# A change to a kernel

A Trainium2 kernel in Tile. Each change is traced through the code before it is run; then its result is given, and at the end why.

## The inputs

From the reference program:

~~~python
D_MODEL = 1024
BATCH = 1
SEQ = 1024
DEPTH = 1
D_MIX = D_MODEL
SB_HEAD_DIM = 64
SB_WIDTH = D_MIX // 2
SB_HEADS = SB_WIDTH // SB_HEAD_DIM
GDN_HEAD_DIM = 128
GDN_WIDTH = D_MIX - SB_WIDTH
GDN_HEADS = GDN_WIDTH // GDN_HEAD_DIM
CONV_WIDTH = 4
CHUNK = 64
BLOCK_Q = 128
EPS = 1e-6
IN_SPLITS = (SB_WIDTH, SB_WIDTH, SB_WIDTH, SB_WIDTH,
             GDN_WIDTH, GDN_WIDTH, GDN_WIDTH, GDN_WIDTH,
             GDN_HEADS, GDN_HEADS)
D_IN = sum(IN_SPLITS)
kernel_name = "hybrid_stickbreak_gated_deltanet_block"
_drawn_inputs = setup_inputs
def setup_inputs(seed: int = 0) -> dict:
    key = jax.random.key(seed)
    ks = jax.random.split(key, 10)
    f32 = jnp.float32
    x = jax.random.normal(ks[0], (BATCH, SEQ, D_MODEL), f32)
    norm1_w = 1.0 + 0.02 * jax.random.normal(ks[1], (DEPTH, D_MODEL), f32)
    w_in = jax.random.normal(ks[2], (DEPTH, D_MODEL, D_IN), f32) * D_MODEL ** -0.5
    sb_norm_w = 1.0 + 0.02 * jax.random.normal(ks[3], (DEPTH, SB_HEAD_DIM), f32)
    gdn_conv_w = jax.random.normal(ks[4], (DEPTH, CONV_WIDTH, 3 * GDN_WIDTH), f32) * CONV_WIDTH ** -0.5
    gdn_A_log = jnp.log(jax.random.uniform(ks[5], (DEPTH, GDN_HEADS), f32, 1.0, 16.0))
    dt = jnp.exp(jax.random.uniform(ks[6], (DEPTH, GDN_HEADS), f32, float(np.log(1e-3)), float(np.log(1e-1))))
    gdn_dt_bias = dt + jnp.log(-jnp.expm1(-dt))
    gdn_norm_w = 1.0 + 0.02 * jax.random.normal(ks[7], (DEPTH, GDN_HEAD_DIM), f32)
    w_out = jax.random.normal(ks[8], (DEPTH, D_MIX, D_MODEL), f32) * D_MIX ** -0.5
    final_norm_w = 1.0 + 0.02 * jax.random.normal(ks[9], (D_MODEL,), f32)
    return {"x": x, "norm1_w": norm1_w, "w_in": w_in, "sb_norm_w": sb_norm_w,
            "gdn_conv_w": gdn_conv_w, "gdn_A_log": gdn_A_log, "gdn_dt_bias": gdn_dt_bias,
            "gdn_norm_w": gdn_norm_w, "w_out": w_out, "final_norm_w": final_norm_w}
def setup_inputs(seed=0):
    import zlib
    import numpy as np
    out = dict(_drawn_inputs(seed))
    spreads = {}
    factors = {'norm1_w': 3.154, 'sb_norm_w': 6.45, 'gdn_norm_w': 7.69, 'final_norm_w': 2.846}
    for name, (base, spread) in spreads.items():
        noise = np.random.default_rng([zlib.crc32(name.encode()), seed]).standard_normal(out[name].shape)
        drawn = base * np.exp(spread * noise) if base else spread * noise
        out[name] = __import__('jax').numpy.asarray(drawn.astype(out[name].dtype))
    for name, factor in factors.items():
        out[name] = (out[name] * factor).astype(out[name].dtype)
    return out
~~~

## The kernel

This version passes the check below. Parts that the changes do not touch are left out, as marked.

~~~python
import heapq
from contextlib import ExitStack
import numpy as np
import concourse.bass as bass
import concourse.tile as tile
from concourse import mybir
from concourse.masks import make_identity
F32 = mybir.dt.float32
F32R = mybir.dt.float32r
I32 = mybir.dt.int32
AF = mybir.ActivationFunctionType
ALU = mybir.AluOpType
AX = mybir.AxisListType
P = 128
T = 1024
D = 1024
NB = T // P
NK = D // P
SBH = 8
SBD = 64
GH = 4
EPS = 1e-6
ORDER = "G0 v1 k0 G1 k1 G2 k2 G3 k3 z4 z5 z6 z7 z0 z1 z2 z3".split()
LOADS = "k0 k1 x0 k2 x1 x2 k3 x3 x4 k4 x5 k5 x6 x7 k6 k7 c0 c1 c2 c3 s c4 c5 c6 c7".split()
WINDOWS = 3
OUT_WEIGHTS, DELTA, WEIGHTS, BANK, WINDOW, OUTPUT, RESULT, DECAYS = -1, 0, 2, 5, 10, 12, 20, 25
SAME = 130
HOPS = {"A": 145, "G": 75, "P": 197, "V": 130, "S": 900}
TO_PE = 70
SLACK = 450
GAP = "gap"
PORT = 60
def _rsqrt(V, pool, y, a, n, tag):
    u = pool.tile([P, n], F32, tag=tag, name=tag) if pool else tag
    V.tensor_scalar(y.bitcast(I32), a.bitcast(I32), -0.5, float(0x5F3759DF), ALU.mult, ALU.add)
    for _ in range(3):
        V.scalar_tensor_tensor(u, y, -0.5, y, ALU.mult, ALU.mult)
        V.tensor_tensor(u, u, a, ALU.mult)
        r = V.scalar_tensor_tensor(y, u, 1.5, y, ALU.add, ALU.mult)
    return r
class Op:
    def __init__(self, eng, ins, cost, prio, seq, table):
        self.eng, self.ins, self.cost, self.prio, self.seq, self.table = eng, ins, cost, prio, seq, table
        self.waits, self.ready, self.end, self.users, self.followers, self.begun = 0, 0.0, None, [], [], False
        self.port = self.late = False
class Region:
    def __init__(self, shape, space, before):
        self.free = int(np.prod(shape[1:]))
        self.space = space
        n = 1 if space == bass.MemoryType.PSUM else 4 * self.free if space == "SB" else -(-self.free * shape[0] // 16)
        self.writer = np.full(n, -1, np.int64)
        self.mark = np.zeros(n, bool)
        self.reads, self.ops, self.before, self.prev, self.open = [], [], before, None, False
# ... lines 54 to 69 left out
    def idle(self, now):
        return not self.open and all(o.end is not None and o.end <= now for o in self.ops)
class Pool:
    def __init__(self, ck, pool, space="SB", before=()):
        self.ck, self.pool, self.space, self.before = ck, pool, space, list(before)
        self.slots, self.all, self.last = {}, [], {}
    def tile(self, shape, dtype, name, tag=None, bufs=1):
        if tag is None:
            t = self.pool.tile(shape, dtype, name=name)
        else:
            t = self.pool.tile(shape, dtype, tag=tag, bufs=bufs, name=name)
        key = tag or name
        slots = self.slots.setdefault(key, [])
        before = list(self.before)
        if len(slots) == bufs:
            old = next((r for r in slots if r.idle(self.ck.now)), None) or next(r for r in slots if not r.open)
            slots.remove(old)
            before += old.ops
        r = Region(shape, self.space, before)
        r.prev = self.last.get(key)
        self.last[key] = r
        slots.append(r)
        self.all.append(r)
        self.ck.regions[t.tensor.name] = r
        return t
    def room(self, tag, bufs):
        slots = self.slots.get(tag, ())
        return len(slots) < bufs or any(r.idle(self.ck.now) for r in slots)
    def ops(self):
        return [o for r in self.all for o in r.ops]
class Fixed:
    def __init__(self, ck, nc, places):
        self.ck, self.nc, self.count = ck, nc, 0
        self.slots, self.at = {}, {}
        for tag, (size, bufs) in places.items():
            at = -(-nc.sbuf_base // 32) * 32
            nc.alloc_sbuf_tensor(f"fixed_{tag}", [P, size * bufs // 4], F32)
            self.slots[tag] = [(at + size * n, None) for n in range(bufs)]
    def tile(self, shape, dtype, name, tag):
        slots = self.slots[tag]
        at, old = next((s for s in slots if s[1] is None or s[1].idle(self.ck.now)), slots[0])
        slots.remove((at, old))
        r = Region(shape, "SB", old.ops if old else ())
        r.prev = old
        slots.append((at, r))
        return self.place(shape, dtype, name, at, r)
    def room(self, tag):
        return any(r is None or r.idle(self.ck.now) for _, r in self.slots[tag])
    def place(self, shape, dtype, name, at, r):
        self.count += 1
        t = self.nc.alloc_sbuf_tensor_at(f"{name}f{self.count}", shape, dtype, offset=at).ap()
        self.at[t.tensor.name] = at
        self.ck.regions[t.tensor.name] = r
        return t
    def words(self, t, name):
        n = t.tensor.name
        return self.place(list(t.shape), F32R, name, self.at[n], self.ck.regions[n])
class Model:
    def __init__(self, engines):
        self.now, self.events, self.seq = 0.0, [], 0
        self.regions = {}
        self.heads = {e: [] for e in "VAGS"}
        self.busy = {e: False for e in "VAGS"}
        self.order = {e: [] for e in "VAGS"}
        self.pe, self.pe_busy, self.pe_began, self.table, self.dma = [], False, 0.0, None, 0.0
        self.prio, self.pe_rows = 0, 128
        self.held = {"V": 0.0, "G": 0.0}
        for e, real in engines.items():
            setattr(self, e, Recorder(self, e, real))
    def hold(self, *tiles):
        for t in tiles:
            self.regions[t.tensor.name].open = True
    def free(self, *tiles):
        for t in tiles:
            self.regions[t.tensor.name].open = False
    def at(self, t, f, *args):
        self.seq += 1
        heapq.heappush(self.events, (t, self.seq, f, args))
    def advance(self):
        t, _, f, args = heapq.heappop(self.events)
        self.now = max(self.now, t)
        f(*args)
# ... lines 152 to 212 left out
    def hop(self, d, op):
        return SAME if d.eng == op.eng != "S" else HOPS[d.eng] + (TO_PE if op.eng == "P" else 0)
    def begin(self, op):
        op.begun = True
        for u in op.followers:
            self.wake(u, self.now)
    def wake(self, u, t):
        u.waits -= 1
        u.ready = max(u.ready, t)
        if not u.waits:
            if u.eng != "P":
                self.at(max(self.now, u.ready), self.arrive, u)
            elif u is self.pe[0]:
                self.pull()
    def finish(self, op):
        op.end = self.now
        for u in op.users:
            self.wake(u, op.end + self.hop(op, u))
        self.at(op.end + HOPS[op.eng] + TO_PE + SLACK, lambda: None)
    def arrive(self, op):
        if op.late:
            op.late = False
            return
        heapq.heappush(self.heads[op.eng], (op.prio, op.seq, op))
        if not self.busy[op.eng]:
            self.start(op.eng)
# ... lines 239 to 259 left out
    def done(self, op):
        self.busy[op.eng] = False
        if op.eng != "S":
            self.finish(op)
        self.start(op.eng)
    def pull(self):
        if self.pe and not self.pe_busy and not self.pe[0].waits:
            op = self.pe[0]
            self.pe_busy = True
            self.begin(op)
            at = max(self.now, op.ready, self.pe_began + op.load)
            self.pe_began = at
            if op.rows != self.pe_rows:
                at += 150
                self.pe_rows = op.rows
            self.at(at + op.cost, self.pe_done)
    def pe_done(self):
        op = self.pe.pop(0)
        self.pe_busy = False
        self.finish(op)
        self.pull()
def rows(ap):
    return next(n for n in (32, 64, 128) if ap.shape[0] <= n)
class Recorder:
    def __init__(self, model, eng, real):
        self.model, self.eng, self.real = model, eng, real
# ... lines 286 to 302 left out
def shares(eng, name, outs, inputs):
    n = sum(ap.space != bass.MemoryType.PSUM and np.prod(ap.shape[1:]) > 1 for ap in inputs)
    if eng == "V" and name in ("tensor_scalar", "tensor_copy") and outs[0].space != bass.MemoryType.PSUM and outs[0].shape[-1] % 2 == 0:
        n += 1
    return eng == "G" and n > 0 or eng == "V" and n > 1
def contiguous(ap):
    n = 1
    for s, m in ap.ap[::-1][:-1] if ap.space != bass.MemoryType.DRAM else ap.ap[::-1]:
        if s != n and m > 1:
            break
        n *= m
    return 4 * n
# ... lines 315 to 345 left out
    def __init__(self, gen, prio, other):
        self.gen, self.prio, self.other = gen, prio, other
        self.waits, self.gate, self.gap = [], None, False
    def ready(self, ck):
        if self.gate and not self.gate():
            return False
        return all(o.end is not None and o.end + HOPS[o.eng] + TO_PE + SLACK <= ck.now for o in self.waits)
def interleave(ck, room, streams):
    while streams:
        now = []
        if not ck.pe:
            free = room()
            now = [s for s in streams if (free or s.prio >= 100) and s.ready(ck)]
        if not now:
            if not ck.events:
                raise RuntimeError("streams wait for each other")
            ck.advance()
            continue
        s = min(now, key=lambda q: (q.gap, q.prio))
        for q in streams:
            q.gap = False
        s.gate, s.waits = None, []
        ck.prio = s.other
        try:
            r = next(s.gen)
        except StopIteration:
            streams.remove(s)
            continue
        if callable(r):
            s.gate = r
        elif r == GAP:
            s.gap = True
        elif isinstance(r, Stream):
            streams.append(r)
        elif r is not None:
            s.waits = r if isinstance(r, list) else [r]
    while ck.events:
        ck.advance()
def block(tc, xT_d, x_d, n1_d, wE_d, wQ_d, wC_d, conv_d, alog_d, dtb_d, mixw_d, wo_d, fnw_d, out_d):
    nc = tc.nc
    ck = Model({"V": nc.vector, "A": nc.scalar, "G": nc.gpsimd, "P": nc.tensor, "S": nc.sync})
    V, A, G, TE, S = ck.V, ck.A, ck.G, ck.P, ck.S
    with ExitStack() as top:
        top.enter_context(tc.manual_schedule(engines={mybir.EngineType.PE}))
        def open_pool(name, space="SB", ctx=top, before=(), **kw):
            if space != "SB":
                kw["space"] = getattr(bass.MemoryType, space)
            return Pool(ck, ctx.enter_context(tc.tile_pool(name=name, bufs=1, **kw)), space, before)
# ... lines 394 to 397 left out
        def pst(tag, bufs):
            return ps.tile([P, 512], F32, tag=tag, bufs=bufs, name=tag)
# ... lines 400 to 403 left out
        stepr = cst.tile([P, 512], F32R, name="step")
# ... lines 405 to 407 left out
        conv = cst.tile([P, 12, 4], F32, name="conv")
        mixw = cst.tile([P, NK], F32, name="mixw")
        rstd = cst.tile([P, NB], F32, name="rstd")
        rs8 = cst.tile([P, NB], F32, name="rs8")
        ns8 = cst.tile([P, NB], F32, name="ns8")
        half = cst.tile([P, SBH], F32, name="half")
        V.memset(half, -0.5)
        root = cst.tile([P, 4], F32, name="root")
        V.memset(root, 0.5)
        def rsqrt(y, a, n):
            return G.tensor_tensor(y, a, half[:, 0:n], ALU.pow)
        eye = fx.tile([P, P], F32, "eye", "sg0")
# ... lines 420 to 422 left out
        rsg = cst.tile([P, GH, NB], F32, name="rsg")
        gsc = {n: cst.tile([P, GH, NB], F32, name=n) for n in ("beta", "cum", "eg", "neg", "egl", "kd")}
        qk_s = dr.tile([8, 2, P, T], F32R, name="qk_s")
        v_s = dr.tile([NB, P, SBH, 2, SBD], F32R, name="v_s")
        gate_s = dr.tile([NK, P, T], F32, name="gate_s")
        g_s = dr.tile([GH, 3, P, T], F32, name="g_s")
        o_s = dr.tile([NB, P, 512], F32, name="o_s")
        og_s = dr.tile([NB, P, GH, P], F32, name="og_s")
        rs_s = dr.tile([NB, P], F32, name="rs_s")
        cum_s = dr.tile([2, GH, NB, P], F32, name="cum_s")
        dt_s = dr.tile([GH, 2, P, 4, P], F32, name="dt_s")
        xd0 = dr.tile([16, 16], F32, name="xd0")
        xds = [dr.tile([32 * 1024 + 528], F32, name=f"xd{i}") for i in range(2)]
        at_ = open_pool("att", side="right")
        proj_ctx = top.enter_context(ExitStack())
        pr = open_pool("pr", side="right")
        px = open_pool("px", ctx=proj_ctx, side="right")
        xh = px.tile([P, NK, T], F32R, name="xh")
        xl = px.tile([P, NK, T], F32R, name="xl")
        s0_ctx = top.enter_context(ExitStack())
        s0 = open_pool("s0", ctx=s0_ctx)
        n1 = s0.tile([P, 24], F32, name="n1")[:, 0:NK]
        rbc = s0.tile([P, T], F32, name="rbc")
        def turned(tp, parts):
            ck.hold(tp)
            for u, a in enumerate(parts):
                if a.dtype == F32R:
                    TE.transpose(tp[:, u * P:(u + 1) * P].bitcast(F32R), a, idr)
                else:
                    TE.transpose(tp[:, u * P:(u + 1) * P], a, ident)
            ck.free(tp)
            yield from ()
        class Columns:
            def __init__(self, e):
                self.e, self.raw, self.hl = e, [], []
            def load(self):
                ck.prio, prio = WEIGHTS, ck.prio
                for u in range(2):
                    r = pr.tile([P, 512], F32, tag="wer", bufs=2, name="wer")
                    S.dma_start(r, wE_d[self.e, :, u * 512:u * 512 + 512])
                    self.raw.append(r)
                ck.prio = prio
            def split(self):
                ck.prio, prio = WEIGHTS, ck.prio
                r = self.raw[len(self.hl)]
                h = pr.tile([P, 4, P], F32R, tag="weh", bufs=3, name="weh")
                l = pr.tile([P, 4, P], F32R, tag="wel", bufs=3, name="wel")
                hf = h.rearrange("p k e -> p (k e)")
                A.activation(hf, r, AF.Copy)
                G.tensor_tensor(l.rearrange("p k e -> p (k e)"), r, hf.bitcast(F32), ALU.subtract)
                self.hl.append((h, l))
                ck.prio = prio
        def mm3(out, lh, ll, rh, rl, start, stop):
            TE.matmul(out, lh, rh, start=start, stop=False)
            TE.matmul(out, lh, rl, start=False, stop=False)
            TE.matmul(out, ll, rh, start=False, stop=stop)
        def later(op, first):
            if not first.begun:
                first.followers.append(op)
                op.late = op.late or not op.waits
                op.waits += 1
        def q_evac(pt, i, half):
            hs = slice(half * 512, (half + 1) * 512)
            j = 2 * i + half
            apart = j in (1, 3, 5)
            if apart:
                pool, tags, bufs = ((at_, ("ah", "al"), 2), (pr, ("kt", "kt"), 2))[j % 4 // 2]
                hi, lo = [pool.tile([P, 512], F32R, tag=tag, bufs=bufs, name="xq") for tag in tags]
            else:
                t = s0.tile([P, 2, 512], F32R, tag="xr", bufs=5, name="xq")
                hi, lo = t[:, 0, :], t[:, 1, :]
            A.activation(hi, pt, AF.Copy)
            V.tensor_tensor(lo, pt, hi.bitcast(F32), ALU.subtract)
            ck.prio, prio = 1, ck.prio
            if apart:
                later(S.dma_start(qk_s[i, 0, :, hs].bitcast(F32), hi.bitcast(F32)), scale)
                later(S.dma_start(qk_s[i, 1, :, hs].bitcast(F32), lo.bitcast(F32)), scale)
            else:
                later(S.dma_start(qk_s[i, :, :, hs].rearrange("a p t -> p a t").bitcast(F32), t.bitcast(F32)), scale)
            ck.prio = prio
        chl = []
        for tag, bufs in (("kh", 1), ("kl", 1), ("q2", 1), ("v2a", 1), ("sg2", 1), ("cc", 2), ("cc", 2), ("sg3", 1)):
            if tag[0] == "s":
                chl.append(fx.tile([P, 2, 520], F32R, "chl", tag))
            else:
                t = at_.tile([P, 1040 + (48 if tag == "kl" else 0)], F32R, tag=tag, bufs=bufs, name="chl")
                chl.append(t[:, 0:1040].rearrange("p (a e) -> p a e", a=2))
        sm = fx.tile([P, 768], F32, "sm", "sg1")
# ... lines 511 to 518 left out
        nc.scalar.dma_start(n1, n1_d)
        A.activation(rs8, half, AF.Copy)
        for _ in range(7):
            TE.matmul(qp[7][:, 0:P], ident, ident, start=True, stop=True)
        raw, loads = [], {}
        for k in range(NK):
            w = s0.tile([P, 512], F32, tag="wcr", bufs=6, name="wq")
            wh = s0.tile([P, 512], F32R, tag="wqh", bufs=2, name="wqh")
            wl = s0.tile([P, 512], F32R, tag="wql", bufs=2, name="wql")
            xr = fx.tile([P, T], F32, f"xr{k}", "kq") if k < 4 else s0.tile([P, T], F32, name=f"xr{k}")
            raw.append(xr)
            lows = []
            for part, u, n in (("w", 0, 1), ("x", 0, 1)) if k else (("x", 0, 2), ("w", 0, 2), ("w", 1, 2), ("x", 1, 2)):
                size = (T if part == "x" else 512) // n
                es = slice(u * size, (u + 1) * size)
                if part == "w":
# ... lines 535 to 537 left out
                    else:
                        A.activation(wh[:, es], w[:, es], AF.Copy)
                    lows.append(V.tensor_tensor(wl[:, es], w[:, es], wh[:, es].bitcast(F32), ALU.subtract))
                else:
                    dma = S.dma_start(xr[:, es], xT_d[k * P:(k + 1) * P, es])
                    A.activation(xh[:, k, es], xr[:, es], AF.Copy, scale=n1[:, k:k + 1])
                    split = [xr[:, es], n1[:, k:k + 1], xh[:, k, es].bitcast(F32), ALU.mult, ALU.subtract]
                    if k or u:
                        V.scalar_tensor_tensor(xl[:, k, es], *split)
# ... lines 547 to 559 left out
            for pair in ((0, 2), (4, 6), (1, 3), (5, 7)):
                for a, (lw, rx) in enumerate(((wh, xh), (wl, xh), (wh, xl))):
                    for j in pair:
                        TE.matmul(qp[j], lw[:, (j // 2) * P:(j // 2) * P + P], rx[:, 0, (j % 2) * 512:(j % 2) * 512 + 512], start=a == 0, stop=False)
        ck.prio = 0.2
        for b in range(NB):
            xr = s0.tile([P, T], F32, tag="xr", bufs=5, name="xr")
            loads[f"x{b}"] = [S.dma_start(xr, x_d[b * P:(b + 1) * P, :])]
            A.activation(xr, xr, AF.Square, accum_out=ssx[:, b:b + 1])
        ck.prio = -0.5
        V.tensor_scalar(ssx, ssx, 1.0 / D, EPS, ALU.mult, ALU.add)
        _rsqrt(V, None, rstd, ssx, NB, ux)
        V.tensor_copy(rcol[:, 0:NB], rstd)
# ... lines 573 to 576 left out
        ck.prio = 0.4
        for b in range(NB):
            wc = s0.tile([P, 520], F32, tag="wcr", bufs=6, name="wcr")
            loads[f"c{b}"] = [S.dma_start(wc, wC_d[:, b, :])]
            A.activation(chl[b][:, 0, :], wc, AF.Copy)
            (V if b < 2 else G).tensor_tensor(chl[b][:, 1, :], wc, chl[b][:, 0, :].bitcast(F32), ALU.subtract)
        loads["s"] = [scale]
# ... lines 584 to 586 left out
        ck.prio = 0.6
# ... lines 588 to 591 left out
        ck.prio = 0.3
        for j in range(8):
            q_evac(qp[j], j // 2, j % 2)
        ck.prio = 3
# ... lines 596 to 599 left out
        ck.prio = 0
        def first(f, *args, bank=BANK, **kw):
            ck.prio, prio = bank, ck.prio
            f(*args, **kw)
            ck.prio = prio
        def v_evac(pt, b, col, h0, scale):
            src = pt[:, col:col + 256].rearrange("p (h d) -> p h d", d=SBD)
            v2 = at_.tile([P, 4, 2, SBD], F32R, tag=("al", "ah")[b % 2], bufs=2, name="v2e")
            A.activation(v2[:, :, 0, :], src, AF.Copy, scale=scale)
            V.scalar_tensor_tensor(v2[:, :, 1, :], src, scale, v2[:, :, 0, :].bitcast(F32), ALU.mult, ALU.subtract)
            S.dma_start(v_s[b, :, h0:h0 + 4, :, :].bitcast(F32), v2.bitcast(F32))
        early = Columns(8)
        early.load()
        early.split()
        early.split()
        vp = [pp(), pp(), pz(), pc(), pz(), pz(), pz(), po()]
        for k0 in range(0, NK, 2):
# ... lines 617 to 620 left out
            for k in (k0, k0 + 1):
                A.activation(xh[:, k, :], raw[k], AF.Copy)
                V.tensor_tensor(xl[:, k, :], raw[k], xh[:, k, :].bitcast(F32), ALU.subtract)
        for b in range(NB):
# ... lines 625 to 629 left out
        ck.prio = 3
# ... lines 631 to 633 left out
        ck.prio = 0
        s0_ctx.close()
        gdn_ctx = top.enter_context(ExitStack())
        gd = open_pool("gd", ctx=gdn_ctx, before=s0.ops())
        xinv = gd.tile([P, 8, P], F32, name="xinv")
        xs = gd.tile([P, 8, 16], F32, name="xs")
        G.memset(xinv, 0.0)
        flags = {}
        gst = {}
        busy = {"w0": 0, "w1": 0, "w2": 0, "w3": 0, "T": 0, "al": 0, "po": 0}
        def values():
            for b in range(NB):
                yield lambda: ps.room("pp", 2)
                bs = slice(b * P, (b + 1) * P)
                pt = pp()
                for k in range(NK):
                    mm3(pt[:, 0:256], xh[:, k, bs], xl[:, k, bs], chl[k][:, 0, 264:520], chl[k][:, 1, 264:520], k == 0, k == NK - 1)
                    if k % 2 and k < NK - 1:
                        yield
                v_evac(pt, b, 0, 4, 1.0)
                yield
            flags["v1"] = True
        def decays(me):
            n32 = GH * NB
            V.tensor_tensor(xg, ga[:, :, 4:8].rearrange("p c h -> p h c"), dtb.unsqueeze(2).to_broadcast([P, GH, NB]), ALU.add)
            V.scalar_tensor_tensor(ab, xg, -1.0, xg, ALU.mult, ALU.max)
            A.activation(ug, ab, AF.Exp, scale=-1.0)
            A.activation(ea, alog, AF.Exp)
            V.tensor_scalar(y1, ug, 2.0, None, ALU.add)
            V.reciprocal(y1, y1)
            V.tensor_tensor(y1, y1, ug, ALU.mult)
            V.tensor_tensor(y2, y1, y1, ALU.mult)
            V.tensor_scalar(hn, y2, 1.0 / 17.0, 1.0 / 15.0, ALU.mult, ALU.add)
            for c in (13.0, 11.0, 9.0, 7.0, 5.0, 3.0, 1.0):
                V.tensor_tensor(hn, hn, y2, ALU.mult)
                V.tensor_scalar(hn, hn, 1.0 / c, None, ALU.add)
            V.tensor_tensor(hn, hn, y1, ALU.mult)
            V.tensor_scalar(xg, xg, 0.0, None, ALU.max)
            V.scalar_tensor_tensor(hn, hn, 2.0, xg, ALU.mult, ALU.add)
            r = V.scalar_tensor_tensor(hn, hn, -1.0, ea.unsqueeze(2).to_broadcast([P, GH, NB]), ALU.mult, ALU.mult)
            hf = hn.rearrange("p h c -> p (h c)")
            yield r
            gp = pz()
            TE.matmul(gp[:, 0:n32], triu, hf, start=True, stop=True)
            TE.matmul(gp[:, n32:2 * n32], ones, hf, start=True, stop=True)
            cum = gsc["cum"]
            fl = lambda t: t.rearrange("p h c -> p (h c)")
# ... lines 681 to 688 left out
            ct = pz()
            TE.transpose(ct[0:n32, 0:P], fl(cum), ident)
            TE.transpose(ct[0:n32, P:2 * P], fl(gsc["eg"]), ident)
            cs = at_.tile([P, 2 * P], F32, tag="al", bufs=2, name="cs")
            V.tensor_copy(cs[0:n32], ct[0:n32, 0:2 * P])
            S.dma_start(cum_s.rearrange("a h c j -> (h c) a j"), cs[0:n32].rearrange("p (a j) -> p a j", a=2))
            yield
            me.other = DECAYS
            for h in range(GH):
                for g in range(2):
                    hc = slice(4 * g, 4 * g + 4)
                    dt = gd.tile([P, 4, P], F32, tag=("kn", "at", "nkv")[(2 * h + g) % 3], bufs=4, name="dt")
# ... lines 701 to 709 left out
        def k_evac(i):
            def evac(pt, half):
                hs = slice(half * 512, (half + 1) * 512)
                hi = pr.tile([P, 512], F32R, tag="sqh", bufs=1, name="sqh")
                first(A.activation, hi, pt, AF.Copy)
                lo = pr.tile([P, 512], F32R, tag="kt", bufs=2, name="kt")
                first(V.tensor_tensor, lo, pt, hi.bitcast(F32), ALU.subtract)
                S.dma_start(qk_s[4 + i, 0, :, hs].bitcast(F32), hi.bitcast(F32))
                return S.dma_start(qk_s[4 + i, 1, :, hs].bitcast(F32), lo.bitcast(F32))
            return evac
        def z_evac(i):
            bank = OUT_WEIGHTS if i == 3 else BANK
            def evac(pt, half):
                hs = slice(half * 512, (half + 1) * 512)
                zs = pr.tile([P, 512], F32, tag="sqh", bufs=1, name="zs")
                first(A.activation, zs, pt, AF.Sigmoid, bank=bank)
                zt = pr.tile([P, 512], F32, tag="kt", bufs=2, name="zt")
                first(V.tensor_tensor, zt, pt, zs, ALU.mult, bank=bank)
                return S.dma_start(gate_s[i, :, hs], zt)
            return evac
        def g_evac(h, kind):
            wv = conv[:, 4 * kind + h, :]
            last = []
            def evac(pt, half):
                pre = gd.tile([P, 515], F32, tag="pre", bufs=2, name="pre")
                if half == 0:
                    V.memset(pre[:, 0:3], 0.0)
                else:
                    A.activation(pre[:, 0:3], last[0][:, 512:515], AF.Copy)
                last.append(pre)
                first(A.activation, pre[:, 3:515], pt, AF.Copy)
                ac = pr.tile([P, 512], F32, tag="kt", bufs=2, name="ac")
                first(A.activation, pt, pre[:, 0:512], AF.Copy, scale=wv[:, 0:1])
                for i in range(1, 4):
                    first(V.scalar_tensor_tensor, ac if i == 3 else pt, pre[:, i:i + 512], wv[:, i:i + 1], pt, ALU.mult, ALU.add)
                sg = pre[:, 0:512]
                A.activation(sg, ac, AF.Sigmoid)
# ... lines 747 to 749 left out
        def projections():
# ... lines 751 to 757 left out
            def take():
                for n, (name, ok) in enumerate(todo):
                    if ok():
                        del todo[n]
# ... lines 762 to 771 left out
            def split(nxt, n):
                while nxt and nxt[1] and len(nxt[1].hl) < n:
                    nxt[1].split()
# ... lines 775 to 815 left out
        def until(name):
            yield lambda: name in flags
            yield flags[name]
        def delta_pre():
            yield from decays(pre)
            for h in range(GH):
                for g in range(2):
                    u = 2 * h + g
                    yield from until(f"l{u}g")
                    yield from gdn_pre(h, g)
        def delta_load():
            yield lambda: "dec" in flags
            for h in range(GH):
                for g in range(2):
# ... lines 830 to 835 left out
                    kq = fx.tile([P, 4, 2, P], F32, "kq", "kq")
# ... lines 837 to 844 left out
                    vt = gd.tile([P, 4, P], F32R, tag="vt", name="vt")
                    flags[f"v{u}g"] = S.dma_start(vt.rearrange("p c t -> p (c t)").bitcast(F32), g_s[h, 2, :, ts])
                    gst[h, g].update(vt=vt)
        def delta_substitute():
            for h in range(GH):
                yield from gdn_sub(h)
        def delta_solve():
            for h in range(GH):
                yield from until(f"x{h}")
                yield from gdn_inv(h)
                for g in range(2):
                    flags[f"i{2 * h + g}"] = True
        def delta_scan():
            for h in range(GH):
                for g in range(2):
                    u = 2 * h + g
                    yield lambda: f"i{u}" in flags
                    yield from until(f"q{u}")
                    yield from gdn_chain(h, g)
                    flags[f"c{u}"] = gst[h, g]["done"]
            flags["g"] = True
        def gdn_pre(h, g):
# ... lines 867 to 869 left out
            kn = gd.tile([P, 4, P], F32, tag="kn", bufs=4, name="kn")
            ss = gd.tile([P, 2, 4], F32, tag="ss", name="ss")
            cb = gd.tile([P, 4, P], F32, tag="cb", name="cb")
            S.dma_start(cb, cum_s[1, h, cs].partition_broadcast(P))
            dt = gd.tile([P, 4, P], F32, tag="dt", bufs=4, name="dt")
            S.dma_start(dt, dt_s[h, g])
            nkv = gd.tile([P, 4, P], F32, tag="nkv", bufs=4, name="nkv")
# ... lines 877 to 888 left out
            r2b = gd.tile([P, 4], F32, tag="r2b", bufs=4, name="r2b")
            V.reciprocal(r2b, ss[:, 0, :])
            G.tensor_tensor(r2b, r2b, gsc["beta"][:, h, cs], ALU.mult)
            mr2b = gd.tile([P, 4], F32, tag="mr2b", name="mr2b")
            r = G.tensor_scalar(mr2b, r2b, -1.0, None, ALU.mult)
            r2k = gd.tile([P, 4], F32, tag="r2k", bufs=4, name="r2k")
            G.tensor_tensor(r2k, r2b, gsc["kd"][:, h, cs], ALU.mult)
            qn = gd.tile([P, 2, 4], F32, tag="qe", bufs=4, name="qn")
# ... lines 897 to 901 left out
            at = gd.tile([P, 4, P], F32, tag="at", bufs=4, name="at")
# ... lines 903 to 926 left out
        def identities():
            S.dma_start(xs.rearrange("p r i -> p (r i)"),
                        xd0.rearrange("(g r) i -> g (r i)", g=2).unsqueeze(0).to_broadcast([64, 2, 128]))
        def gdn_sub(h):
# ... lines 931 to 933 left out
            bd = dr.tile([32, 32, 32], F32, tag="bd", bufs=2, name="bd")
# ... lines 935 to 942 left out
            br = gd.tile([P, 16, 32], F32, tag="bs", name="br")
# ... lines 944 to 946 left out
            for k in range(15):
                n = 15 - k
                tm = gd.tile([P, 8, 16], F32, tag="tm", name="tm")
# ... lines 950 to 955 left out
            xe = dr.tile([64, P], F32, tag="xe", bufs=2, name="xe")
# ... lines 957 to 961 left out
        def gdn_inv(h):
# ... lines 963 to 967 left out
            nb = gd.tile([P, 16, 32], F32, tag="br", name="nb")
            S.dma_start(nb.rearrange("p k i -> p (k i)")[:, 0:496], bdf[:, 16:512].unsqueeze(1).to_broadcast([32, 4, 496]))
            xa = gd.tile([P, 4, 32], F32, tag="xc", name="xa")
            S.dma_start(xa.rearrange("p r i -> p (r i)"), rows)
            xb = gd.tile([P, 16, 16], F32, tag="xb", name="xb")
            yield S.dma_start(xb.rearrange("p k i -> p (k i)"), xe.rearrange("(n u) f -> n (u f)", u=2).unsqueeze(1).to_broadcast([32, 4, 256]))
            def times(dst, left, right):
                for v in range(2):
                    t = gd.tile([P, 2, 16, 16], F32, tag="tt", bufs=2, name="tt")
                    G.tensor_tensor(t, left[:, 2 * v:2 * v + 2, 0:16].unsqueeze(2).to_broadcast([P, 2, 16, 16]),
                                    right[:, :, 0:16].rearrange("p k j -> p j k").unsqueeze(1).to_broadcast([P, 2, 16, 16]), ALU.mult)
                    r = V.tensor_reduce(dst[:, 2 * v:2 * v + 2, :], t, AX.X, ALU.add)
                return r
            yx = gd.tile([P, 4, 16], F32, tag="yt", name="yx")
# ... lines 982 to 984 left out
            xc = gd.tile([P, 8, 32], F32, tag="xc", name="xc")
            yield S.dma_start(xc, xd[0:32768].rearrange("(g c b r i) -> (b r) (g c) i", g=2, c=4, b=4, r=32, i=32))
            wc = gd.tile([P, 8, 32], F32, tag="wc", name="wc")
            r = V.transpose(wc.rearrange("p c i -> p (c i)"), xc.rearrange("p c i -> p (c i)"))
            wy = gd.tile([P, 8, 64], F32, tag="br", name="wy")
            W = wy[0:64]
# ... lines 991 to 1002 left out
            y1 = gd.tile([P, 8, 32], F32, tag="yt", name="y1")
# ... lines 1004 to 1035 left out
        def gdn_chain(h, g):
# ... lines 1037 to 1039 left out
            X = xinv[:, 4 * g:4 * g + 4, :]
            sso = gd.tile([P, 4], F32, tag="sso", name="sso")
            s_prev = gst[h, 0].get("state")
            pend = []
            for j in range(4):
# ... lines 1045 to 1049 left out
                else:
                    TE.matmul(ks, kq[:, j, 0, :], s_prev, start=True, stop=True)
                    xc = gd.tile([P, P], F32, tag="xct", bufs=2, name="xct")
                    yield V.scalar_tensor_tensor(xc, ks, gsc["neg"][:, h, c:c + 1], nkv[:, j, :], ALU.mult, ALU.add)
                TE.matmul(tx, X[:, j, :], xc, start=True, stop=True)
                vr = gd.tile([P, P], F32, tag="vr", bufs=2, name="vr")
                r = None
                if c < NB - 1:
                    v2 = gd.tile([P, P], F32, tag="v2", bufs=2, name="v2")
# ... lines 1059 to 1061 left out
                if c < NB - 1:
                    ds = pz()[:, 0:P]
                    TE.matmul(ds, kn[:, j, :], v2, start=True, stop=True)
                    s_new = gd.tile([P, P], F32, tag="state", bufs=3, name="state")
# ... lines 1066 to 1072 left out
                def out(c=c, j=j, s_in=s_prev, vr=vr):
                    ob = pz()[:, 0:P]
                    if c > 0:
                        TE.matmul(ob, kq[:, j, 1, :], s_in, start=True, stop=False)
                    TE.matmul(ob, at[:, j, :], vr, start=(c == 0), stop=True)
                    oe = gd.tile([P, P], F32, tag="goe", bufs=2, name="goe")
                    A.activation(oe, ob, AF.Copy)
                    S.dma_start(og_s[c, :, h, :], oe)
                    A.activation(ob, ob, AF.Square, accum_out=sso[:, j:j + 1])
                    return t_s
# ... lines 1083 to 1093 left out
        def attention():
            yield lambda: "v1" in flags and "dec" in flags
            for i in range(2):
                ccs.append(at_.tile([P, T + 1], F32, tag="cc", bufs=2, name="cc"))
                V.memset(ccs[i][:, T:T + 1], 0.0)
            for h in range(SBH):
                yield lambda: f"k{h // 2}" in flags
                kh = at_.tile([P, 1040], F32R, tag="kh", name="kh")[:, 16:1040]
                kl = at_.tile([P, T], F32R, tag="kl", name="kl")
                q2 = at_.tile([P, T], F32R, tag="q2", name="q2")
                i, r = h // 2, slice((h % 2) * 64, (h % 2) * 64 + 64)
                loads = []
                twice = lambda a: a[r, :].unsqueeze(1).to_broadcast([SBD, 2, T])
                for t, src in ((q2, qk_s[i, :, r, :].rearrange("n d t -> d n t")), (kh, twice(qk_s[4 + i, 0])), (kl, twice(qk_s[4 + i, 1]))):
                    loads.append(S.dma_start(t.bitcast(F32), src.bitcast(F32)))
# ... lines 1109 to 1117 left out
        def attention_values():
            yield lambda: "v1" in flags and "dec" in flags
            for h in range(SBH):
                yield lambda: h == 0 or f"e{h - 1}3" in flags
                hd["v", h] = v2 = at_.tile([P, NB, P], F32R, tag="v2a", name="v2a")
                flags[f"va{h}"] = S.dma_start(v2.bitcast(F32), v_s[:, :, h].rearrange("b s u d -> s b (u d)").bitcast(F32))
        def window(h, w, tok):
            q2, kh, kl = hd[h]
            sg2 = fx.tile([P, 2, 256 * (w + 1)], F32, "sg", f"sg{w}")
            prods = []
            for i in range(2):
# ... lines 1129 to 1132 left out
                cuts = (0, 384, end) if end == 640 else (*range(0, end, 512), end)
                for s0, s1 in list(zip(cuts, cuts[1:]))[::-1]:
                    n = s1 - s0
                    z = pz()
                    TE.matmul(z[:, 0:n], q2[:, b * P:(b + 1) * P], kh[:, s0:s1], start=True, stop=False)
                    TE.matmul(z[:, 0:n], q2[:, b * P:(b + 1) * P], kl[:, s0:s1], start=False, stop=True)
                    A.activation(sg[:, s0:s1], z[:, 0:n], AF.Sigmoid, scale=rs8[:, b:b + 1])
                    A.activation(z[:, 0:n], z[:, 0:n], AF.Sigmoid, scale=ns8[:, b:b + 1])
                    own = step[:, 512 - n:512][:, ::-1] if s1 == end else step[:, 0:1].to_broadcast([P, n])
                    V.tensor_tensor_scan(cc[:, s0:s1][:, ::-1], z[:, 0:n][:, ::-1], own,
                                         0.0 if s1 == end else cc[:, s1:s1 + 1], ALU.mult, ALU.max)
                    if s0:
                        yield
                prods.append(G.tensor_tensor(sg[:, 0:end], sg[:, 0:end], cc[:, 1:end + 1], ALU.mult))
# ... lines 1147 to 1151 left out
            st = fx.words(sg2, "st")
            parts = []
            for j in range(w + 2):
                if j <= w:
                    yield lambda: busy["al"] < 2
                    busy["al"] += 1
                    blocks = [(s, i) for s in (2 * j, 2 * j + 1) for i in range(2) if s <= 2 * w + i]
                    n = len(blocks)
                    tp = pz()
                    yield from turned(tp, [st[:, i, s * P:(s + 1) * P] for s, i in blocks])
                    ah = at_.tile([P, 512], F32R, tag="ah", bufs=2, name="ah")
                    al = at_.tile([P, 512], F32R, tag="al", bufs=2, name="al")
                    A.activation(ah[:, 0:n * P], tp[:, 0:n * P], AF.Copy)
                    r = V.tensor_tensor(al[:, 0:n * P], tp[:, 0:n * P], ah[:, 0:n * P].bitcast(F32), ALU.subtract)
                    if j == w:
                        busy["T"] = 0
                        busy[tok] = 0
                    parts.append((ah, al, r))
                    yield
                if j == 0:
                    continue
                if j == 1:
                    yield lambda: busy["po"] == 0
                    busy["po"] = 1
                    ov = po()
                    yield from until(f"va{h}")
                    v2 = hd["v", h]
                ah, al, r = parts[j - 1]
                yield r
                for s in (2 * (j - 1), 2 * (j - 1) + 1):
                    i0 = 0 if s <= 2 * w else 1
                    c = slice(256 * (s % 2), 256 * (s % 2) + (1 if i0 else 2) * P)
                    for m, t in enumerate((ah, al)):
                        TE.matmul(ov[:, i0 * P:256], v2[:, s, :], t[:, c], start=(s == 0 and m == 0), stop=(s == 2 * w + 1 and m == 1))
                busy["al"] -= 1
                if j < w + 1:
                    yield
            o2 = fx.tile([P, 256], F32, "o2", "o2")
            yield A.activation(o2, ov[:, 0:256], AF.Copy)
            busy["po"] = 0
            op = pz()
            ot = fx.words(o2, "ot")
            for i in range(2):
                TE.transpose(op[:, i * P:(i + 1) * P].bitcast(F32R), ot[:, i * P:(i + 1) * P], idr)
            oe = at_.tile([P, 2, SBD], F32, tag="oe", bufs=2, name="oe")
            V.tensor_reduce(oe, op[:, 0:256].rearrange("p (i u d) -> p i d u", i=2, u=2), AX.X, ALU.add)
            flags[f"e{h}{w}"] = S.dma_start(o_s[2 * w:2 * w + 2, :, h * SBD:(h + 1) * SBD].rearrange("b t d -> t b d"), oe)
            yield
        wts = {}
        pools = {}
        def weights_of(pool, ks, tag, bufs):
            ks = list(ks)
            raws = {}
            def load(k):
                r = pool.tile([P, D], F32, tag=tag, bufs=bufs, name="wor")
                raws[k] = r, S.dma_start(r, wo_d[k * P:(k + 1) * P, :])
            for k in ks[:2]:
                load(k)
            for n, k in enumerate(ks):
                w, landed = raws[k]
                yield landed
                wh, wl = [pool.tile([P, D], F32R, name=f"wo{c}{k}") for c in "hl"]
                A.activation(wh, w, AF.Copy, scale=mixw[:, k:k + 1])
                wts[k] = wh, wl, V.scalar_tensor_tensor(wl, w, mixw[:, k:k + 1], wh.bitcast(F32), ALU.mult, ALU.subtract)
                if n + 2 < len(ks):
                    load(ks[n + 2])
        def out_weights():
            yield lambda: "g" in flags
            gdn_ctx.close()
            pools[0] = open_pool("f0", before=gd.ops())
            flags["pool0"] = True
            yield from weights_of(pools[0], range(4, 8), "xr", 3)
        def out_weights_attention():
            yield lambda: "proj" in flags and "pool0" in flags
            proj_ctx.close()
            pools[1] = open_pool("f1", before=px.ops(), side="right")
            flags["pool1"] = True
            yield from weights_of(pools[1], range(4), "wr", 2)
            fnw = wts["fnw"] = pools[1].tile([P, D], F32, name="fnw")
            S.dma_start(fnw, fnw_d.partition_broadcast(P))
        def block_inputs():
            mg = fx.tile([P, 2, 512], F32, "mg", "kq")
            return mg, mg[:, 0, :], mg[:, 1, :].rearrange("p (k t) -> p k t", k=4)
        def split(pool, mg, gt):
            tp = pz()
            mw = fx.words(mg, "mw")
            yield from turned(tp, [mw[:, 0, j * P:(j + 1) * P] for j in range(4)])
            fv = pools[0].tile([P, 512], F32, tag="mf", name="mf")
            V.tensor_tensor(fv, tp, gt.rearrange("p k t -> p (k t)"), ALU.mult)
            ck.free(mg)
            mh, ml = [pool.tile([P, 4, P], F32R, tag=f"m{c}", bufs=3, name=f"m{c}") for c in "hl"]
            A.activation(mh.rearrange("p k t -> p (k t)"), fv, AF.Copy)
            r = G.tensor_tensor(ml.rearrange("p k t -> p (k t)"), fv, mh.rearrange("p k t -> p (k t)").bitcast(F32), ALU.subtract)
            ck.hold(mh, ml)
            return mh, ml, r
        ready = {}
        def block_tile(b, name):
            return pools[0].tile([P, D], F32, tag="xr", bufs=3, name=name) if b < 3 else pools[1].tile([P, D], F32, tag="yr", bufs=5, name=name)
        def enter_delta():
            yield lambda: "pool0" in flags and "z7" in flags and len(wts) > 1
            f0 = pools[0]
            for b in range(NB):
# ... lines 1254 to 1256 left out
                S.dma_start(gt, gate_s[4:8, :, b * P:(b + 1) * P].rearrange("k e t -> e k t"))
                ck.hold(mg)
                for g in range(GH):
                    gs = slice(g * P, (g + 1) * P)
# ... lines 1261 to 1264 left out
        def enter_x():
            yield lambda: ("in", 0, 1) in ready
            for b in range(NB):
                yield lambda: b < 3 or "pool1" in flags
                xs_[b] = block_tile(b, "xr")
                S.dma_start(xs_[b], x_d[b * P:(b + 1) * P, :])
                ck.hold(xs_[b])
                yield
        def prepare(g):
            for b in range(NB):
                yield lambda: ("in", b, g) in ready and (b < 3 or f"{'ad'[g]}{b - 3}" in flags) and (b > 2 or g or f"d{5 + b}" in flags)
                mg, gt, r = ready["in", b, g]
                yield r
                yield lambda: ps.room("pz", 4)
                ready[b, g] = yield from split(pools[0], mg, gt)
                yield
        def product(b, g, parts):
            yield lambda: (b, g) in ready
            mh, ml, r = ready[b, g]
# ... lines 1284 to 1298 left out
        def products_delta():
            for b in range(NB):
                for got in product(b, 1, (slice(0, 512), slice(512, D))):
                    if not isinstance(got, tuple):
                        yield got
                        continue
                    n, hs, yp, xr = got
                    r = V.tensor_tensor(xr[:, hs], yp, xr[:, hs], ALU.add)
                    if n == 1:
                        flags[f"d{b}"] = r
                        ck.free(*ready[b, 1][:2])
                    yield
        def enter_attention():
            yield lambda: "pool1" in flags and "z3" in flags and 3 in wts
            f0, f1 = pools[0], pools[1]
            for b in range(NB):
# ... lines 1315 to 1320 left out
                sq = f0.tile([P, 512], F32, tag="sq", name="sq")
                A.activation(sq, mx, AF.Square)
                ss = f0.tile([P, SBH], F32, tag="ssb", name="ssb")
                V.tensor_reduce(ss, sq.rearrange("p (h d) -> p h d", d=SBD), AX.X, ALU.add)
                rs = f0.tile([P, SBH], F32, tag="rsb", name="rsb")
# ... lines 1326 to 1329 left out
        def products_attention():
            yield lambda: f"d{NB - 1}" in flags
            for b in range(NB):
# ... lines 1333 to 1335 left out
                for got in product(b, 0, parts):
# ... lines 1337 to 1340 left out
                    if sy is None:
                        sy = pools[0].tile([P, 3], F32, tag="sy", bufs=2, name="sy")
                        yf = block_tile(0, "yf") if last else y
                    V.tensor_tensor(y[:, hs], yp, y[:, hs], ALU.add)
                    junk = pools[1].tile([P, 584], F32, tag="yj", name="yj")
# ... lines 1346 to 1358 left out
                    ry = pools[0].tile([P, 1], F32, tag="ry", bufs=2, name="ry")
# ... lines 1360 to 1385 left out
        for ops in ck.order.values():
            for a, b in zip(ops, ops[1:]):
                tc.add_manual_dep(b.ins, a.ins.name, order, reason="order")
def kernel(x, norm1_w, w_in, sb_norm_w, gdn_conv_w, gdn_A_log, gdn_dt_bias, gdn_norm_w, w_out, final_norm_w):
    import numpy as np
    import concourse.bacc as bacc
    from concourse.bass_utils import run_bass_kernel_spmd
    arrays = layout(x, norm1_w, w_in, sb_norm_w, gdn_conv_w, gdn_A_log, gdn_dt_bias, gdn_norm_w, w_out, final_norm_w)
    nc = bacc.Bacc("TRN2", target_bir_lowering=False, num_devices=1, dynamic_dma_scratch_size=1024)
    args = [nc.dram_tensor(n, a.shape, mybir.dt.from_np(a.dtype), kind="ExternalInput").ap() for n, a in arrays.items()]
    args.append(nc.dram_tensor("out", (T, D), F32, kind="ExternalOutput").ap())
    with tile.TileContext(nc, schedule_with_timeline_sim=True) as tc:
        block(tc, *args)
    r = run_bass_kernel_spmd(nc, [arrays], core_ids=[0])
    return r.results[0]["out"].reshape(1, T, D)
# ... lines 1401 to 1416 left out
~~~

## The check

Each version is built for the chip and then run in the instruction-level simulator with its race detector on. The run must end, and the outputs must be finite and agree with the reference within bounds. A version can fail by a data race, a semaphore race, a deadlock, NaN or inf, wrong values, a read of memory that it has not written, or a refusal by the build. The simulator fills memory that was never written with NaN and refuses most reads of bytes that still belong to an earlier tile. Tile gives a tile its slot at its first write; tiles of one tag take their slots in the order in which the code first writes them, while other ready work may be reordered; a deadlock over slots is found when the kernel is built. The race detector takes semaphore waits and drains, with what follows from them, as order. Queue order serves between TensorE's matmuls and transposes, except in the row-tile case below; on another engine it does not order a compute instruction's write after an earlier compute instruction's read, whatever the distance. It also counts as data races, when nothing orders them, two engines on one PSUM bank and 32-partition quadrant, reads included; two matmuls from different row tiles of one tiling mode into one bank and quadrant; and two Pool instructions in which different Q7 cores both read or both write the same 16 partitions, the cores being counted from each operand's start partition. A wait on an engine's compute instruction covers its earlier compute instructions. Most reads of SBUF or PSUM bytes last written under another tensor's name are refused, padding included.

## Change 1, to the kernel above

~~~diff
--- before.py
+++ after.py
@@ -484,12 +484,11 @@
         def q_evac(pt, i, half):
             hs = slice(half * 512, (half + 1) * 512)
             j = 2 * i + half
-            apart = j in (1, 3, 5)
+            apart = j == 3
             if apart:
-                pool, tags, bufs = ((at_, ("ah", "al"), 2), (pr, ("kt", "kt"), 2))[j % 4 // 2]
-                hi, lo = [pool.tile([P, 512], F32R, tag=tag, bufs=bufs, name="xq") for tag in tags]
+                hi, lo = [pr.tile([P, 512], F32R, tag="kt", bufs=2, name="xq") for _ in range(2)]
             else:
-                t = s0.tile([P, 2, 512], F32R, tag="xr", bufs=5, name="xq")
+                t = at_.tile([P, 2, 512], F32R, tag="ahl", bufs=2, name="xq") if j in (1, 5) else s0.tile([P, 2, 512], F32R, tag="xr", bufs=5, name="xq")
                 hi, lo = t[:, 0, :], t[:, 1, :]
             A.activation(hi, pt, AF.Copy)
             V.tensor_tensor(lo, pt, hi.bitcast(F32), ALU.subtract)
@@ -602,12 +601,18 @@
             ck.prio, prio = bank, ck.prio
             f(*args, **kw)
             ck.prio = prio
+        v2p = [None]
         def v_evac(pt, b, col, h0, scale):
             src = pt[:, col:col + 256].rearrange("p (h d) -> p h d", d=SBD)
-            v2 = at_.tile([P, 4, 2, SBD], F32R, tag=("al", "ah")[b % 2], bufs=2, name="v2e")
+            if b % 2 == 0:
+                v2p[0] = at_.tile([P, 2, 4, 2, SBD], F32R, tag="ahl", bufs=2, name="v2e")
+                ck.hold(v2p[0])
+            v2 = v2p[0][:, b % 2]
             A.activation(v2[:, :, 0, :], src, AF.Copy, scale=scale)
             V.scalar_tensor_tensor(v2[:, :, 1, :], src, scale, v2[:, :, 0, :].bitcast(F32), ALU.mult, ALU.subtract)
             S.dma_start(v_s[b, :, h0:h0 + 4, :, :].bitcast(F32), v2.bitcast(F32))
+            if b % 2:
+                ck.free(v2p[0])
         early = Columns(8)
         early.load()
         early.split()
@@ -689,7 +694,7 @@
             ct = pz()
             TE.transpose(ct[0:n32, 0:P], fl(cum), ident)
             TE.transpose(ct[0:n32, P:2 * P], fl(gsc["eg"]), ident)
-            cs = at_.tile([P, 2 * P], F32, tag="al", bufs=2, name="cs")
+            cs = at_.tile([P, 8 * P], F32, tag="ahl", bufs=2, name="cs")[:, 0:2 * P]
             V.tensor_copy(cs[0:n32], ct[0:n32, 0:2 * P])
             S.dma_start(cum_s.rearrange("a h c j -> (h c) a j"), cs[0:n32].rearrange("p (a j) -> p a j", a=2))
             yield
@@ -1159,14 +1164,14 @@
                     n = len(blocks)
                     tp = pz()
                     yield from turned(tp, [st[:, i, s * P:(s + 1) * P] for s, i in blocks])
-                    ah = at_.tile([P, 512], F32R, tag="ah", bufs=2, name="ah")
-                    al = at_.tile([P, 512], F32R, tag="al", bufs=2, name="al")
+                    ahl = at_.tile([P, 2, 512], F32R, tag="ahl", bufs=2, name="ahl")
+                    ah, al = ahl[:, 0, :], ahl[:, 1, :]
                     A.activation(ah[:, 0:n * P], tp[:, 0:n * P], AF.Copy)
                     r = V.tensor_tensor(al[:, 0:n * P], tp[:, 0:n * P], ah[:, 0:n * P].bitcast(F32), ALU.subtract)
                     if j == w:
                         busy["T"] = 0
                         busy[tok] = 0
-                    parts.append((ah, al, r))
+                    parts.append((ahl, r))
                     yield
                 if j == 0:
                     continue
@@ -1176,18 +1181,18 @@
                     ov = po()
                     yield from until(f"va{h}")
                     v2 = hd["v", h]
-                ah, al, r = parts[j - 1]
+                ahl, r = parts[j - 1]
+                ov2 = ov.rearrange("p (m t) -> p m t", m=2)
                 yield r
                 for s in (2 * (j - 1), 2 * (j - 1) + 1):
                     i0 = 0 if s <= 2 * w else 1
                     c = slice(256 * (s % 2), 256 * (s % 2) + (1 if i0 else 2) * P)
-                    for m, t in enumerate((ah, al)):
-                        TE.matmul(ov[:, i0 * P:256], v2[:, s, :], t[:, c], start=(s == 0 and m == 0), stop=(s == 2 * w + 1 and m == 1))
+                    TE.matmul(ov2[:, :, i0 * P:256], v2[:, s, :], ahl[:, :, c], start=s == 0, stop=s == 2 * w + 1)
                 busy["al"] -= 1
                 if j < w + 1:
                     yield
             o2 = fx.tile([P, 256], F32, "o2", "o2")
-            yield A.activation(o2, ov[:, 0:256], AF.Copy)
+            yield V.tensor_tensor(o2, ov[:, 0:256], ov[:, 256:512], ALU.add)
             busy["po"] = 0
             op = pz()
             ot = fx.words(o2, "ot")
~~~

### Trace

1. The hunks, in order.
   - `q_evac`: `apart` shrinks to `j == 3` (two "kt" tiles in `pr`). j = 1 and 5 take one `[P, 2, 512]` tile of the new tag "ahl" in `at_`, and the other j keep "xr" in `s0`.
   - `v_evac`: one `[P, 2, 4, 2, SBD]` "ahl" tile per pair of blocks, under `ck.hold` from even b to odd b.
   - `decays`: `cs` becomes columns 0:256 of an "ahl" tile of 1024 words.
   - `window`, first part: `ah` and `al` become halves of one `[P, 2, 512]` "ahl" tile, and `parts` holds `(ahl, r)`.
   - `window`, product: one matmul per s writes both halves of the PSUM tile `ov` through `ov2`.
   - `window`, end: `o2` comes from a VectorE add of `ov[:, 0:256]` and `ov[:, 256:512]` instead of a ScalarE copy.

2. Space. The old tags were "ah" and "al", two slots each of 512 × 4 = 2048 bytes, 8192 bytes per partition. The new tag has two slots of 1024 × 4 = 4096 bytes, again 8192. Every "ahl" tile holds 1024 words: 2·512, 2·4·2·64 and 8·128. The total does not grow.

3. `q_evac`. Does the joint DMA still match its source? For j = 1, i = 0 and hs = 512:1024. `qk_s[i, :, :, hs].rearrange("a p t -> p a t")` is `[128, 2, 512]`, and `t` is `[128, 2, 512]`, with hi at a = 0 and lo at a = 1. The split DMAs wrote those same two planes. For j = 3, two "kt" tiles take two of two slots as before. `later(..., scale)` is kept on the joint DMA. This closes.

4. `v_evac` over b. At b = 0 the tile is made and held, and half 0 is written and stored. At b = 1 `v2p[0][:, 1]` is used and then freed. At b = 2 a second tile goes to the other slot, at b = 4 a slot is reused, and b = 7 frees the last. Each half is `[P, 4, 2, 64]`, so the slices `v2[:, :, 0, :]` and `v2[:, :, 1, :]` keep their shapes.

   Can `cs` meet two open tiles, so that `next(r for r in slots if not r.open)` finds none? Only one v2e tile is held at a time, because a new one is made only after the odd b freed the last. `cs` therefore always finds an unheld slot.

   Could a slot wait form a cycle? The held tile's second half waits for the next block's matmuls, which write `pp` tiles and not "ahl". A `cs` between the two trips takes the other slot, whose accessors were recorded earlier. No cycle appears in the printed lines.

5. `cs`. `V.tensor_copy(cs[0:n32], ct[0:n32, 0:2 * P])` writes 32 partitions × 256 columns, and the DMA reads exactly `cs[0:n32]`. The rest of the slot is not read under this name. Closed.

6. Attention slots. `yield lambda: busy["al"] < 2` and the increment precede each tile, and the decrement follows its matmuls, so at most two are live, which equals `bufs=2`. The windows share the counter as before. The attention gate `"v1" in flags and "dec" in flags` puts all v2e work ahead in code order.

7. Are the words of `ahl` that the new matmul reads written? For j < w there are four blocks, n = 4, so 512 columns of both halves are written. For j = w the blocks are (2w, 0), (2w, 1), (2w+1, 1), so n = 3 and 384 columns are written. In the product, s = 2w reads c = 0:256. s = 2w+1 has i0 = 1 and reads c = 256:384. Both halves are covered, by ScalarE for half 0 and VectorE for half 1. `yield r` paces the model; the data order comes from Tile's tracking of both writers.

8. Matmul shape and accumulation. With i0 = 0 the output `ov2[:, :, 0:256]` is 2 × 256 = 512 fp32, one 2 KiB bank, and the moving operand is `[128, 2, 256]` = 512 columns, the limit. With i0 = 1 it is `[128, 2, 128]` on both sides, 256 columns in each. Does the start flag clear anything needed? It is set only at s = 0, which always has i0 = 0 and overwrites all 512 columns. Later s up to 2w+1 add where the bits are set. Half 0 gathers the `ah` products and half 1 the `al` products. Their sum is what the old sequence accumulated in 256 columns, so the arithmetic is sound up to the final add.

9. The final add. `yield V.tensor_tensor(o2, ov[:, 0:256], ov[:, 256:512], ALU.add)` has two tensor inputs, each `[128, 256]`, both slices of the PSUM tile `ov` that TensorE wrote. Neither is a `[P, 1]` pointer scalar. Is that legal for VectorE? The Trainium skill's PSUM page states that a VectorE instruction may take at most one tensor input from PSUM, and that the chip reads a second one as zeros without an error. The exempt forms are pointer scalars and the `MATCH_VALUE_LOAD` pairs, and `tensor_tensor` is neither. The removed ScalarE copy had one PSUM input. The neighbouring `V.tensor_reduce(oe, ...)` adds two halves of `op` through a single PSUM operand, which is allowed. This new operand pair breaks the rule on every window of every head.

10. What the breach does. A builder check can see both operands in PSUM; whether it refuses them is not printed. If it lets the instruction through, a model of the chip would drop half 1, the `al` correction. The result would then be finite, with only a small residue lost, which the bounds may or may not notice. A simulator without the rule would compute the full sum.

11. Weighing. Steps 2 to 8 close. Step 9 is certain on every schedule and is met at the build, before any value exists. The likeliest first failure is refusal of the add with two PSUM tensor inputs, with wrong values second and a pass third if nothing enforces the rule.

Verdict before the run: the build refuses it (chance of passing: 14 in 100).

### Result

The version was refused by the build.

~~~text
AssertionError: tensor_tensor: in0 and in1 cannot both be in PSUM; an instruction reads at most one non-scalar input from PSUM (copy one to SBUF first)
  line 1385, in block: interleave(ck, lambda: ps.room("pz", 4),
  line 370, in interleave: r = next(s.gen)
  line 1195, in window: yield V.tensor_tensor(o2, ov[:, 0:256], ov[:, 256:512], ALU.add)
  line 289, in call: ins = f(*args, **kw).ins
~~~

## Trying a fix

Step 9 of the trace found this fault. In `window`, `in0` is `ov[:, 0:256]` and `in1` is `ov[:, 256:512]`, both tensors in PSUM, and the assertion stops the first such `tensor_tensor`. A repair has to sum both halves through one PSUM operand.

~~~diff
--- before.py
+++ after.py
@@ -1193,5 +1193,5 @@
                     yield
             o2 = fx.tile([P, 256], F32, "o2", "o2")
-            yield V.tensor_tensor(o2, ov[:, 0:256], ov[:, 256:512], ALU.add)
+            yield V.tensor_reduce(o2, ov.rearrange("p (m t) -> p t m", m=2), AX.X, ALU.add)
             busy["po"] = 0
             op = pz()
~~~

The reduce reads `ov` as one `[128, 256, 2]` operand and writes `[128, 256]`, so each output is column t plus column 256 + t. The call has the form of the one for `oe`, takes no new tile, and all 512 columns are written at s = 0. The remaining risk is a slot wait or race around the "ahl" tiles, which the refusal hid; the two slots and the counter `busy["al"]` speak against it. Chance of passing: 79 in 100.

The patched version passed the check.

The run confirms that the single-operand reduce builds and that the whole version passes with it; it was not run on a chip. The patch cures the fault, adds no ordering of its own and gives up no part of the change. The hunks for the "ahl" tiles passed together with it, and no run tested one of them alone. The printed lines show no second place with this slip. The try is too strict where it says that a repair "has to sum both halves through one PSUM operand": the message names another, which is to copy one half to SBUF first and then add it to the half in PSUM.

## Why change 1 failed

The Trainium skill's PSUM page limits a VectorE instruction to one tensor input from PSUM. The builder asserts the same when a `window` stream records the instruction, so no values exist.

Before the change the high and low products accumulated in the same 256 columns of `ov`, and the ScalarE copy into `o2` had a single PSUM input. Splitting the sums created the need for an add across PSUM.

The trace in hindsight. The forecast was right, and step 9 decided it. The result settles the doubt left open in step 10, "whether it refuses them is not printed": the builder refuses.

Step 4 has false words. It lets slot reuse begin at b = 4, but `q_evac` for j = 1 and 5 has already made two "ahl" tiles, which take both slots, so the tile of b = 0 already reuses one. It also says that the next block's matmuls "write `pp` tiles"; that is printed for `values`, while the earlier list `vp` also holds `pz`, `pc` and `po` tiles. None of these is an "ahl" tile, and the patched version keeps these lines and passes, so neither slip hid a fault. Step 9 is loose where it says that the reduce into `oe` adds "two halves of `op`": with `"p (i u d) -> p i d u"` it adds the two 64-column halves of each 128-column block. It still has a single PSUM operand, so the point of the comparison holds.

The counts of steps 2 and 8 recount the same: 8192 bytes before and after, 512 columns at i0 = 0 and 2 × 128 = 256 at i0 = 1. The patched version keeps the slot, hold and matmul changes that steps 2 to 8 examined.

To carry over. When a change gives a VectorE instruction new operands, as here by splitting one PSUM accumulation into two halves that must be combined, count its tensor inputs in PSUM: the build refuses a `tensor_tensor` with both of its inputs there.
